# A change to a kernel

A Trainium2 kernel in raw Bass. Each change is traced through the code before it is run; then its result is given, and at the end why.

## The inputs

From the reference program:

~~~python
D_MODEL = 1024
BATCH = 1
SEQ = 512
DEPTH = 2
DEC_BATCH = 8
DEC_SEQ = 1
PAST_LEN = 1024
PAGE_SIZE = 128
N_A_LAYERS = DEPTH // 2
N_B_LAYERS = DEPTH - N_A_LAYERS
A_HEADS = 8
A_DK = D_MODEL // A_HEADS
A_DV = D_MODEL // A_HEADS
CONV_W = 4
CHUNK = 64
A_QKV = 2 * A_HEADS * A_DK + A_HEADS * A_DV
A_IN = A_QKV + A_HEADS * A_DV + 2 * A_HEADS
B_HEADS = 16
B_KV_HEADS = 4
B_HD = D_MODEL // B_HEADS
B_GROUP = B_HEADS // B_KV_HEADS
WINDOW = 128
BLOCK = 128
ROT_DIM = B_HD // 4
ROPE_THETA = 500000.0
D_FF = 2816
N_EXPERTS = 8
TOP_K = 2
D_FF_EXPERT = 1024
N_DENSE = (DEPTH + 1) // 2
N_MOE = DEPTH // 2
EPS = 1e-6
kernel_name = "yoco_gdn_swa_sink_moe_step"
~~~

The reference program's inputs, by name, type and shape:

~~~text
x_prompt: float32 [1, 512, 1024]
x_sample: float32 [8, 1, 1024]
state_conv: float32 [1, 8, 3, 3072]
state_delta: float32 [1, 8, 8, 128, 128]
cache_k_win: float32 [8, 128, 4, 64]
cache_v_win: float32 [8, 128, 4, 64]
a_norm: float32 [1, 1024]
a_w_in: float32 [1, 1024, 4112]
a_conv_w: float32 [1, 4, 3072]
a_A_log: float32 [1, 8]
a_dt_bias: float32 [1, 8]
a_o_norm: float32 [1, 128]
a_w_out: float32 [1, 1024, 1024]
kv_norm: float32 [1024]
w_kv: float32 [1024, 512]
k_norm: float32 [64]
b_norm: float32 [1, 1024]
b_w_q: float32 [1, 1024, 1024]
b_q_norm: float32 [1, 64]
b_sinks: float32 [1, 16]
b_w_o: float32 [1, 1024, 1024]
ffn_norm: float32 [2, 1024]
dense_w_gu: float32 [1, 1024, 5632]
dense_w_down: float32 [1, 2816, 1024]
moe_router: float32 [1, 1024, 8]
moe_router_b: float32 [1, 8]
moe_w_gu: float32 [1, 8, 1024, 2048]
moe_w_down: float32 [1, 8, 1024, 1024]
~~~

## The kernel

This version passes the check below. Parts that the changes do not touch are left out, as marked.

~~~python
from contextlib import ExitStack
import numpy as np
import concourse.bass as bass
from concourse import mybir
F32 = mybir.dt.float32
F32R = mybir.dt.float32r
I32 = mybir.dt.int32
ALU = mybir.AluOpType
ACT = mybir.ActivationFunctionType
AX = mybir.AxisListType.X
ds = bass.ds
D = 1024
KT = D // 128
TP, TS = 512, 8
NT = TP + TS
# ... lines 16 to 19 left out
NCH = TP // C
FF = 2816
NFF = FF // 128
NE, FE = 8, 1024
SLOTS = 160
BASE = 128
OVER = SLOTS - BASE
FAR = 65536
ROUNDS = -(-NT // SLOTS)
BH, BKV, HD = 16, 4, 64
# ... lines 30 to 35 left out
CI, CONE, CU, CHALFEYE = (128 * i for i in range(4))
# ... lines 37 to 47 left out
CFIRST = CHEAD + 16
CPAIR = CFIRST + (NCH + 1) * NE
# ... lines 50 to 57 stand in the diff
NVEC = 43
def constants():
# ... lines 60 to 65 left out
    at = i % 64
# ... lines 67 to 97 left out
    t[:, CPAIR:CPAIR + 2] = i[:, None] % BH // 8 == np.arange(2)[None, :]
    t[:TS, CLIVE] = 1.0
# ... lines 100 to 106 stand in the diff
        self.eng, self.sem, self.base, self.k = eng, sem, base, 0
    def link(self, ins):
# ... lines 109 to 116 left out
    return [ctx.enter_context(nc.sbuf_tensor(f"{name}_{part}", [128, KT, NT], F32R)) for part in ("hi", "lo")]
def placed(nc, name, shape, dt, at):
    return nc.alloc_sbuf_tensor_at(name, shape, dt, offset=at)
# ... lines 120 to 122 left out
    def sb(name, shape, dt=F32):
        c.base[name] = -(-nc.sbuf_base // 32) * 32
        return ctx.enter_context(nc.sbuf_tensor(name, shape, dt))
    c.sem = lambda name: nc.alloc_semaphore(name=name)
# ... lines 127 to 132 left out
    c.scratch = sb("scratch", [128, 2, NT])
    c.pair = sb("pair", [128, 2, NT])
    c.P = ctx.enter_context(nc.psum_tensor("P", [128, 8, 512], F32))
# ... lines 136 to 139 left out
def cols(c, at, n=128):
    return c.cst[:, at:at + n] if at < NEARLY else c.late[:, at - NEARLY:at - NEARLY + n]
# ... lines 142 to 145 left out
def load_chunk(c, sp, number, s, src, wait=True):
# ... lines 147 to 158 left out
    else:
        dst = c.w_raw[:, s, 0:k_tiles * width].rearrange("p (k f) -> p k f", k=k_tiles)
        half = k_tiles // 2
        parts = [(dst[:, 0:half], src[:, 0:half]), (dst[:, half:], src[:, half:])]
    for to, of in parts:
# ... lines 164 to 173 left out
class Stream:
# ... lines 175 to 178 left out
    def piece(self, g, raw, *split):
# ... lines 180 to 182 left out
        to = lambda ap: ap.rearrange("p (k i g d) -> p k i g d", k=KT, i=2, g=2)[:, :, :, g]
# ... lines 184 to 186 left out
    def start(self, c, sp, wait=True):
# ... lines 188 to 195 left out
    def split_hi(self, nc, c, act, i, j):
        full = 16 * self.parts
        act.wait_ge(c.raw_loaded[j % 2], i * full + (16 * self.base + full * (j // 2 + 1)))
        for g in range(self.pieces):
            raw, hi = self.piece(g, c.w_raw[:, j % 2], c.w_hi[:, j % 2])
            ins = nc.scalar.activation(hi, raw, ACT.Copy)
        ins.then_inc(c.hi_done, 1)
    def split_lo(self, nc, c, dve, i, j):
        dve.wait_ge(c.hi_done, self.number(i, j) + 1)
        for g in range(self.pieces):
            raw, hi, lo = self.piece(g, c.w_raw[:, j % 2], c.w_hi[:, j % 2], c.w_lo[:, j % 2])
            ins = nc.vector.tensor_tensor(lo, raw, hi.bitcast(F32), ALU.subtract)
        ins.then_inc(c.lo_done, 1)
def over(eng, n, body):
# ... lines 210 to 264 left out
def load_phase(nc, c, io, L, st):
    xt, rows, crow, srow, junk = L.x_tokens, L.vector_rows, L.conv_rows, L.state_rows, L.square_junk
# ... lines 267 to 270 left out
    ab_cleared, L.ab_loaded = c.sem("gate_cleared"), c.sem("gate_loaded")
    ident = cols(c, CI)
# ... lines 273 to 371 left out
    sem = lambda s: c.sem(f"in_{s}")
# ... lines 373 to 520 left out
        ins = three_products(nc, out, w_hi[:, k], w_lo[:, k], c.x_hi[:, k], c.x_lo[:, k], k == 0, k == KT - 1)
    return ins
LEVELS = (2, 4, 8, 16, 32)
HL = AH // 2
# ... lines 525 to 528 left out
        self.at = {who: 0 for who in steps}
    def done(self, ins, who, i, *steps):
        for step in steps:
# ... lines 532 to 538 left out
def delta_phase(nc, c, io, L, sp_next, early, split):
# ... lines 540 to 553 left out
    sem = lambda s: c.sem(f"delta_{s}")
# ... lines 555 to 560 left out
    L.s_stored, L.stored = s_stored, stored
    gates_pe, gates_dve = sem("gates_pe"), sem("gates_dve")
    ident, ones = cols(c, CI), cols(c, CONE)
    both = (0, 1)
    bank = lambda g, b: c.P[:, 4 * g + b].rearrange("p (h x) -> p h x", h=HL)
    half = lambda g, b, i: c.P[:, 4 * g + b, 256 * i:256 * i + 256].rearrange("p (h x) -> p h x", h=HL)
# ... lines 567 to 581 left out
    S = L.s_state
# ... lines 583 to 597 left out
    with nc.Block() as block:
# ... lines 599 to 618 left out
        def _(pool):
# ... lines 620 to 667 left out
                    chain[g].done(nc.gpsimd.tensor_tensor(big("S", g, n + 1), big("S", g, n), per_head(small("e_last", g, n)), ALU.mult),
                                  "pool", n, "S_dec")
# ... lines 670 to 691 left out
            for n in range(NCH):
                more, last = n + 1 < NCH, n == NCH - 1
# ... lines 694 to 729 left out
        def _(pe):
# ... lines 731 to 738 left out
            def blocks(to, lhs, rhs):
# ... lines 740 to 776 left out
            def first(g, n):
# ... lines 778 to 914 left out
            for n in range(NCH):
                more, last = n + 1 < NCH, n == NCH - 1
# ... lines 917 to 989 left out
        def _(act):
# ... lines 991 to 1084 left out
            for n in range(NCH):
                more, last = n + 1 < NCH, n == NCH - 1
# ... lines 1087 to 1132 left out
        def _(dve):
# ... lines 1134 to 1167 left out
            def first(g, n):
# ... lines 1169 to 1233 left out
            def sample_pads():
                dve.wait_ge(s_cleared, 3)
                for i, part in enumerate((1, 0)):
                    to = pads[i].rearrange("p (h b) j -> p h (b j)", b=TS)[:, :, ::TS + 1]
# ... lines 1238 to 1290 left out
            for n in range(NCH):
                more, last = n + 1 < NCH, n == NCH - 1
# ... lines 1293 to 1377 left out
        self.nc, self.c, self.st = nc, c, st
# ... lines 1379 to 1464 left out
def gate_up_tensor(nc, c, pe, number, at, ready, gate_read, up_read, j, norm=None):
# ... lines 1466 to 1478 left out
def dense_phase(nc, c, io, inward, st_gu, st_down, sp_next, L, onward, nxt, sems):
# ... lines 1480 to 1482 left out
    with nc.Block() as block:
# ... lines 1484 to 1500 left out
        def _(pe):
# ... lines 1502 to 1509 left out
            def down(i, last):
# ... lines 1511 to 1597 left out
class ExpertChunks:
    def __init__(self, c, raw, hi, lo):
        self.raw, self.hi, self.lo = raw, hi, lo
# ... lines 1601 to 1609 left out
        self.at = {what: m for m, what in enumerate(order)}
    def source(self, io, m):
        kind, e, q = self.order[m]
        if kind == "down":
            return io["moe_w_down"][0][e][q * 128:(q + 1) * 128]
        half = slice(0, FE) if kind == "gate" else slice(FE, 2 * FE)
# ... lines 1616 to 1620 left out
    def split_hi(self, nc, act, r, m):
# ... lines 1622 to 1624 left out
        nc.scalar.activation(self.hi[m % 6], self.raw[s], ACT.Copy).then_inc(self.hi_done, 1)
    def split_lo(self, nc, dve, r, m):
        dve.wait_ge(self.hi_done, r * self.n + (m + 1))
        dve.wait_ge(self.used, r * self.n + (m + 3))
        nc.vector.tensor_tensor(self.lo[m % 6], self.raw[m % len(self.raw)], self.hi[m % 6].bitcast(F32),
                                ALU.subtract).then_inc(self.lo_done, 1)
    def wait_used(self, eng, r, m):
        eng.wait_ge(self.used, r * self.n + (m + 9))
# ... lines 1633 to 1639 stand in the diff
     counted, slots_ready, g_diff, g_exp, picked, indexed, index_ready, rel_ready) = (sem(s) for s in
        ("h_turned", "h_copied", "h_squared", "gained", "logits_ready", "ms_ready", "root_ready", "rstd_ready", "hs_ready",
         "hs_stored", "own", "chosen_ready", "counted", "slots_ready", "g_diff", "g_exp", "picked", "indexed", "index_ready",
         "rel_ready"))
    (round_open, passed, x_turned, x_scaled, xo_done, x_hi_done, x_lo_done, sg_done, f_done, f_turned, f_hi_done, f_lo_done,
     fo_done, y_act, y_dve, near_in, summed, stored) = (sem(s) for s in
        ("round_open", "passed", "x_turned", "x_scaled", "xo_done", "x_hi_done", "x_lo_done", "sg_done", "f_done", "f_turned",
         "f_hi_done", "f_lo_done", "fo_done", "y_act", "y_dve", "near_in", "summed", "stored"))
# ... lines 1648 to 1654 stand in the diff
    y_stored = [sem("y_stored0"), sem("y_stored1")]
    far_in = [sem(f"far_in{n}") for n in range(NCH + 1)]
    NB = NCH + 1
    blocks = [(n, 128 if n < NCH else TS) for n in range(NB)]
# ... lines 1659 to 1671 left out
    xr_over = [x_lo[0:OVER, (2 + e) * D:(3 + e) * D] for e in range(2)]
    x_f = c.pair[:].rearrange("p a t -> p (a t)")[:, 0:D]
    near = [x_lo[:, n * D:(n + 1) * D] for n in range(NCH)] + [x_f[0:TS]]
# ... lines 1675 to 1683 stand in the diff
    of_group = lambda b: c.P[b * OVER:(b + 1) * OVER, 6, 0:256]
    place_bank = (4, 0, 2, 6, 4)
    wide = lambda bank: c.P[:, bank:bank + 2]
    flat2 = lambda ap: ap.rearrange("p (b f) -> p b f", b=2)
    gain = c.vec[:, VF + 8:VF + 8 + KT].unsqueeze(2)
    ident = cols(c, CI)
    n_tiles = KT
    lg, one, two, cand, tmp, chosen, past, comb, slots, kept, rel = (L.r_work[:, i] for i in range(11))
# ... lines 1692 to 1698 left out
    with nc.Block() as block:
        @block.sync
        def _(sp):
            st.rest(c, sp)
            bound = sp.alloc_register("sp_rounds")
            with sp.Fori(0, bound) as r:
                sp.sem_inc(round_open, 1)
                def store_y(e):
                    done = y_stored[e % 2]
                    sp.wait_ge(y_act, r * (NE - 1) + (e + 1))
                    sp.sem_inc(passed, 1)
                    sp.wait_ge(y_dve, r * (NE - 1) + (e + 1))
                    sp.sem_inc(passed, 1)
                    base = r * (NE * SLOTS) + e * SLOTS
                    sp.dma_start(ys[ds(base, BASE)], y_rows[e % 2][:, 0:D]).then_inc(done, 16)
                    for b in range(4):
                        sp.dma_start(ys[ds(base + BASE, OVER), b * 256:(b + 1) * 256],
                                     y_rows[e % 2][b * OVER:(b + 1) * OVER, D:D + 256]).then_inc(done, 16)
# ... lines 1717 to 1724 left out
                for n, rows in blocks:
                    sp.wait_ge(summed, r * NB + (n + 1))
                    sp.sem_inc(passed, 1)
                    to = io["y_prompt"][0, n * 128:(n + 1) * 128] if n < NCH else io["y_sample"].rearrange("b s d -> (b s) d")
# ... lines 1729 to 1734 left out
        def _(pool):
            pool.wait_ge(hs_stored, 16 * NB)
            bound = pool.alloc_register("pool_rounds")
            with pool.Fori(0, bound) as r:
# ... lines 1739 to 1749 left out
                def read_table():
                    of_slot = slot_tokens[ds(r * (NE * SLOTS), NE * SLOTS)].rearrange("(e s) w -> s e w", e=NE)
                    pool.wait_ge(table_out, r * (32 * NB) + 32 * NB)
                    pool.sem_inc(passed, 1)
                    pool.dma_start(L.index[:, 2:NE], of_slot[0:BASE, 2:NE, 0], allow_slow_non_contiguous=True).then_inc(table_in, 16)
                    pool.dma_start(L.index[0:OVER, NE + 2:2 * NE], of_slot[BASE:SLOTS, 2:NE, 0], allow_slow_non_contiguous=True).then_inc(table_in, 16)
                    pool.wait_ge(table_in, r * 32 + 32)
                    pool.sem_inc(passed, 1)
                for e in range(2):
                    pool.wait_ge(index_ready, r * 4 + (2 * e + 1))
                    pool.sem_inc(passed, 1)
                    gather_x(e)
                    pool.wait_ge(index_ready, r * 4 + (2 * e + 2))
                    pool.sem_inc(passed, 1)
                    gather_over(e)
                pool.wait_ge(slots_ready, 1)
                for row_of in (L.lo_row, L.hi_row):
                    for n, rows in blocks:
                        pool.indirect_dma_start(out=slot_tokens[:, :],
# ... lines 1769 to 1781 stand in the diff
                    gather_x(e)
                    gather_over(e)
                pool.wait_ge(xo_turned, r * NE + NE)
                pool.sem_inc(passed, 1)
                for done, n, past_ones in ((y_stored[0], 320, 240), (y_stored[1], 240, 240)):
                    pool.wait_ge(done, r * n + past_ones)
                    pool.sem_inc(passed, 1)
# ... lines 1789 to 1791 left out
                pool.sem_inc(passed, 1)
                for n, rows in blocks:
                    gather_y(far[n], L.hi_row, n, rows, far_in[n])
                for n, rows in blocks:
                    pool.wait_ge(far_in[n], r * 16 + 16)
                    pool.sem_inc(passed, 1)
                pool.wait_ge(near_in, r * (16 * NB) + 16 * NB)
                pool.sem_inc(passed, 1)
                load_bound(pool, bound)
        @block.tensor
        def _(pe):
            pe.sem_inc(w.used, 8)
# ... lines 1804 to 1814 left out
            def turn_and_score(g):
# ... lines 1816 to 1818 left out
                for n, rows in blocks:
                    to = c.P[:, 4, n * 128:(n + 1) * 128] if n < NCH else c.P[0:rows, 5, 0:128]
# ... lines 1821 to 1839 left out
            def index(e, bank, picks):
                pe.wait_ge(picked, picks)
                for first, many, to in ((0, BASE, bank), (BASE, OVER, bank - 1)):
                    for n, rows in blocks:
                        ins = pe.matmul(c.P[0:many, to, 0:2], L.pick_hi[0:rows, e, n, first:first + many],
                                        L.token_hi[0:rows, n], start=(n == 0), stop=(n == NCH))
                    ins.then_inc(indexed, 1)
            index(0, 5, 1)
            bound = pe.alloc_register("pe_rounds")
            with pe.Fori(0, bound) as r:
# ... lines 1850 to 1869 left out
                def products(kind, e, p, bank, over, at, hi, lo, extra):
                    pair = (2 * p, 2 * p + 1)
# ... lines 1872 to 1895 left out
                    else:
                        more(False)
                        base(True)
# ... lines 1899 to 1907 stand in the diff
                            ins = pe.matmul(c.P[b * OVER:(b + 1) * OVER, over, 0:256], fo[:, t % 2, t // 2 * OVER:(t // 2 + 1) * OVER],
# ... lines 1909 to 1915 stand in the diff
                                ins = pe.matmul(c.P[:, bank + b], a[:, t], x[:, b * 512:(b + 1) * 512],
                                                start=False, stop=(t == KT - 1 and a is lo))
                            if b:
# ... lines 1919 to 1924 stand in the diff
                        for y, done in ((last_over_hi, over_hi_done), (last_over_lo, over_lo_done)):
                            if n == 0:
                                pe.wait_ge(done, r * 4 + 4)
                            pe.matmul(c.P[0:rows, place_bank[n] + b], spread_over[:, n * 128:n * 128 + rows], y[:, at],
# ... lines 1929 to 1938 left out
                def down(e, p, bank, over, hi, lo, fo):
# ... lines 1940 to 1943 left out
                for e in range(NE):
# ... lines 1945 to 1960 left out
                    for p in range(4):
                        for _ in project("up", e, p, 2, 256):
                            if p == 0:
                                pe.wait_ge(sg_done, r * NE + (e + 1))
                        if p == 1 and e < NE - 1:
# ... lines 1966 to 1974 stand in the diff
                                    pe.wait_ge(xo_done, r * NE + (e + 2))
                            if e == NE - 1 and p == 1:
                                turn_f(e, 0, 6)
# ... lines 1978 to 1987 stand in the diff
                pe.sem_inc(passed, 1)
# ... lines 1989 to 1992 left out
                for n in range(2, NB):
                    if n == NCH:
                        pe.wait_ge(summed, r * NB + 1)
                        pe.sem_inc(passed, 1)
# ... lines 1997 to 2001 left out
        def _(act):
# ... lines 2003 to 2035 left out
            with act.Fori(0, bound) as r:
# ... lines 2037 to 2039 left out
                def high_first(at, n):
                    act.wait_ge(x_scaled, r * (NE + 1) + n)
                    nc.scalar.activation(xg_hi[0][:, at], of_k(x_f)[:, at], ACT.Copy).then_inc(x_hi_done, 1)
                def high_f(e, bank, to):
                    act.wait_ge(f_turned, r * NE + (e + 1))
                    nc.scalar.activation(to.rearrange("p (b t) s -> p b (t s)", b=2), wide(bank), ACT.Copy).then_inc(f_hi_done, 1)
# ... lines 2046 to 2050 left out
                for m in range(w.n):
                    kind, e, q = w.order[m]
# ... lines 2053 to 2058 left out
                    if kind == "down" and q == KT - 1 and e < NE - 1:
# ... lines 2060 to 2062 left out
                        nc.scalar.activation(y_rows[e % 2][:, 0:512], c.P[:, 4], ACT.Copy).then_inc(y_act, 1)
                    if kind == "down" and q == KT - 1 and e == NE - 1:
                        act.wait_ge(over_cleared, r + 1)
                        act.wait_ge(last_over, r + 1)
                        for b in range(4):
                            nc.scalar.activation(diagonal(last_over_hi, b), of_group(b), ACT.Copy).then_inc(over_hi_done, 1)
                        act.wait_ge(last_bank, r + 1)
                        nc.scalar.activation(last_y_hi[:, 0:512], c.P[:, 2], ACT.Copy).then_inc(last_hi, 1)
                        w.wait_used(act, r, m)
                        nc.scalar.activation(last_y_hi[:, 512:D], c.P[:, 3], ACT.Copy).then_inc(last_hi, 1)
                    if m + AHEAD < w.n:
                        w.split_hi(nc, act, r, m + AHEAD)
                    if (kind, q) == ("gate", 3) and e:
# ... lines 2076 to 2081 stand in the diff
        @block.vector
        def _(dve):
            chain = Chain(dve, own)
            tt = lambda to, a, b, op: chain.link(nc.vector.tensor_tensor(to, a, b, op))
            ts = lambda to, a, s0, s1, *ops: chain.link(nc.vector.tensor_scalar(to, a, s0, s1, *ops))
            stt = lambda to, a, s, b, o0, o1: chain.link(nc.vector.scalar_tensor_tensor(to, a, s, b, o0, o1))
# ... lines 2088 to 2092 left out
            nc.vector.tensor_tensor(L.router[:], L.router[:], gain.broadcast_to([128, KT, NE]), ALU.mult).then_inc(gained, 1)
# ... lines 2094 to 2133 left out
            dve.sem_inc(chosen_ready, 1)
# ... lines 2135 to 2137 left out
            dve.sem_inc(chosen_ready, 1)
            nc.vector.tensor_tensor(g2, m2, m1, ALU.subtract).then_inc(g_diff, 1)
            count = c.P[:, 7, 0:NB * NE]
            dve.wait_ge(counted, 1)
            tt(flat(slots), count, cols(c, CFIRST, NB * NE), ALU.add)
            ts(flat(cand), count, float(SLOTS), None, ALU.is_gt)
            for r in range(2, ROUNDS):
                stt(flat(cand), count, float(SLOTS * r), flat(cand), ALU.is_gt, ALU.add)
# ... lines 2146 to 2152 stand in the diff
                                        rel[:, :, e:e + 1].broadcast_to(shape), ALU.is_equal).then_inc(picked, 1)
            def take_index(e, bank, done):
                dve.wait_ge(indexed, done)
                nc.vector.tensor_copy(L.index[:, e:e + 1], c.P[:, bank, 0:1]).then_inc(index_ready, 1)
                dve.wait_ge(indexed, done + 1)
                nc.vector.tensor_copy(L.index[0:OVER, NE + e:NE + e + 1], c.P[0:OVER, bank - 1, 0:1]).then_inc(index_ready, 1)
# ... lines 2159 to 2177 left out
            dve.wait_ge(hs_ready, NB)
            dve.wait_ge(slots_ready, 1)
            nc.vector.tensor_copy(left, L.rounds[:])
# ... lines 2181 to 2216 stand in the diff
                    nc.vector.scalar_tensor_tensor(L.h_tok[0:rows, n], near[n][0:rows], g_lo[0:rows, n:n + 1], L.h_tok[0:rows, n],
                                                   ALU.mult, ALU.add).then_inc(near_added, 1)
                def add_far(n, rows):
                    dve.wait_ge(far_in[n], r * 16 + 16)
                    dve.wait_ge(near_added, r * NB + (n + 1))
                    nc.vector.scalar_tensor_tensor(L.h_tok[0:rows, n], far[n], g_hi[0:rows, n:n + 1], L.h_tok[0:rows, n],
                                                   ALU.mult, ALU.add).then_inc(far_added, 1)
                def add_last(n, rows):
                    dve.wait_ge(placed_rows, r * NB + (n + 1))
                    dve.wait_ge(far_added, r * NB + (n + 1))
# ... lines 2227 to 2230 left out
                def low_x(e):
                    dve.wait_ge(x_turned, r * (2 * NE) + (2 * e + 2))
                    nc.vector.tensor_tensor(of_k(x_f), wide(0).rearrange("p b (k s) -> p (b k) s", k=4),
                                            gain.broadcast_to([128, KT, BASE]), ALU.mult).then_inc(x_scaled, 1)
                    over_x(e)
                def over_x(e):
                    dve.wait_ge(xo_turned, r * NE + (e + 1))
                    nc.vector.tensor_tensor(L.xo[:, e % 2], c.P[:, 7, 256:512].rearrange("p (k s) -> p k s", k=KT),
                                            gain.broadcast_to([128, KT, OVER]), ALU.mult).then_inc(xo_done, 1)
# ... lines 2240 to 2243 left out
                def low_f(e, bank, over, hi, lo, fo):
                    dve.wait_ge(f_hi_done, r * NE + (e + 1))
                    rows = lambda ap: ap.rearrange("p (b t) s -> p b (t s)", b=2)
                    nc.vector.tensor_tensor(rows(lo), wide(bank), rows(hi.bitcast(F32)), ALU.subtract).then_inc(f_lo_done, 1)
                    nc.vector.tensor_copy(fo, c.P[:, over, 256:512]).then_inc(fo_done, 1)
# ... lines 2249 to 2269 left out
                for m in range(w.n):
                    kind, e, q = w.order[m]
# ... lines 2272 to 2285 left out
                    if (kind, q) == ("gate", 4) and e:
                        low_f(e - 1, 4, 7, L.f_hi[:], L.f_lo[:], fo_t.rearrange("p u s -> p (u s)"))
                    if kind == "up" and e < NE - 1:
                        if q == 3:
# ... lines 2290 to 2304 stand in the diff
                for b in range(4):
                    dve.wait_ge(over_hi_done, r * 4 + (b + 1))
# ... lines 2307 to 2313 left out
                for n in range(NB):
                    if n + 1 < NB:
                        add_far(*blocks[n + 1])
                    add_last(*blocks[n])
                dve.wait_ge(indexed, r * 4 + 4)
# ... lines 2319 to 2325 stand in the diff
AUX = ("k_sum0", "k_sum1", "cache0", "cache1", "v", "k_turn0", "k_turn1", "q0", "k_rows", "q1", "q2", "q3", "q4", "q5", "q6", "q7")
AUX_AT = {(2, 0): "k_sum0", (2, 1): "k_sum1", (3, 0): "cache0", (3, 1): "cache1", (4, 0): "v", (4, 1): "k_turn0", (5, 0): "k_turn1",
# ... lines 2328 to 2341 left out
def score(nc, c, pe, L, i):
    blk, j, _ = place_of(i)
    keys = 128 * tiles_of(i)
    to = score_bank(c, i)
# ... lines 2346 to 2355 left out
        self.nc, self.c, self.L = nc, c, L
# ... lines 2357 to 2367 left out
        nc, L = self.nc, self.L
# ... lines 2369 to 2385 left out
def project_phase(nc, c, io, inward, other, st_kv, st_q, nxt, sp_next, L):
    sem = lambda s: c.sem(f"kvq_{s}")
# ... lines 2388 to 2390 left out
    L.sinks_ready, L.cache_stored, L.v_in, L.r_in = sem("sinks_ready"), sem("cache_stored"), v_in, small_in
    L.weights = Weights(nc, c, L)
    L.turned_q = turned
    L.scored, mask_ready, L.one_q, blank = sem("scored"), sem("mask_ready"), sem("one_q"), sem("blank")
# ... lines 2395 to 2404 left out
    ident = cols(c, CI)
# ... lines 2406 to 2685 left out
def attend_parts(nc, c, L):
    sem = lambda s: c.sem(f"attend_{s}")
# ... lines 2688 to 2696 left out
    at, blocks = place_of, tiles_of
    keys = lambda i: 128 * blocks(i)
    half = lambda g: slice(g * HD, g * HD + HD)
    out = lambda u: c.P[:, 6 + u % 2].rearrange("p (t q) -> p t q", t=GQ)
    x_at = lambda u: (slice(None), slice(4 * (u % 2), 4 * (u % 2) + 4), slice(u // 2 * 128, u // 2 * 128 + 128))
    ident = cols(c, CI)
    kT, pT, new_pT, p, st = L.k_turned, L.old_probs_t, L.new_probs_t, L.one_probs, L.one_stat
# ... lines 2704 to 2707 left out
    def on_tensor(pe):
# ... lines 2709 to 2761 left out
        def one_turn_back():
            pe.wait_ge(one_picked, 1)
            pe.transpose(a[:, 0:128], p[:, 0:128], ident).then_inc(one_ready, 1)
# ... lines 2765 to 2773 left out
    def on_scalar(act):
        def take_turned(i):
            act.wait_ge(turned, i + 1)
            if i >= 2:
                act.wait_ge(valued, i - 1)
            nc.scalar.activation(L.probs_t[:, i % 2, 0], c.P[:, 4], ACT.Copy).then_inc(placed_act, 1)
        def high(u):
            act.wait_ge(valued, 2 * u + 2)
            nc.scalar.activation(c.x_hi[x_at(u)], out(u), ACT.Copy).then_inc(out_hi, 1)
# ... lines 2783 to 2786 left out
        def one_copy():
            act.wait_ge(one_ready, 2)
            nc.scalar.activation(pT[:].rearrange("p (b w) -> p b w", b=2)[:, :, 0:128].rearrange("p b (c r) -> p b c r", c=4)[:, :, :, 0:BH],
                                 a[:, 0:128].rearrange("p (c b h) -> p b c h", c=4, b=2), ACT.Copy).then_inc(one_copied, 1)
            nc.scalar.activation(new_pT[0:TS], b2[0:TS, 0:128], ACT.Copy).then_inc(one_copied, 1)
        def one_high():
            act.wait_ge(one_ready, 4)
            for g in range(2):
# ... lines 2795 to 2805 stand in the diff
                high(i // 2 - 1)
# ... lines 2807 to 2868 left out
def decoder_step(nc, io):
# ... lines 2870 to 2875 left out
    down = io["dense_w_down"][0].rearrange("(s k p) n -> s p k n", s=2, p=128)
    s_down = Stream(s_gu.end, 2 * KT, lambda i, j: down[j, :, :, ds(i * 128, 128)])
# ... lines 2878 to 2881 left out
    s_o = Stream(s_q.end, 4, lambda i, j: [w_o[g][:, :, :, ds(i * 512 + j * 256, 256)] for g in range(2)], parts=4)
# ... lines 2883 to 2889 stand in the diff
        L = Layer()
        def alloc(ctx, tag="", **shapes):
            return [ctx.enter_context(nc.sbuf_tensor(name + tag, shape, F32R if name.endswith(("_hi", "_lo")) else F32))
                    for name, shape in shapes.items()]
        nothing = lambda sp: None
        with ExitStack() as layer_a:
# ... lines 2896 to 2933 left out
            with ExitStack() as ctx:
# ... lines 2935 to 2944 left out
                over = [placed(nc, f"over_{w}", [128, n, 512], F32, c.base[w])
                        for w, n in (("w_hi", 8), ("w_lo", 8), ("scratch", 2), ("pair", 2))]
                w_hi, w_lo, scratch, pair = ([b[:, i] for i in range(n)] for b, n in zip(over, (8, 8, 2, 2)))
# ... lines 2948 to 2989 left out
        L.router, L.r_bias = alloc(whole, router=[128, KT, NE], r_bias=[128, NE])
        cosg_at = -(-nc.sbuf_base // 32) * 32
        L.cosg, L.rotg = alloc(whole, cosg=[128, NT], rotg=[128, 128])
# ... lines 2993 to 3007 left out
        with ExitStack() as ctx:
# ... lines 3009 to 3031 left out
            (L.raw_more, L.more_hi, L.more_lo, L.h_tok, L.hs, L.xo, L.f_hi, L.f_lo, L.pick_hi, L.token_hi, L.r_work, L.r_stat,
             L.r_sum, L.table) = alloc(
                 ctx, "_moe", raw_more=[128, 2, CHUNK], more_hi=[128, CHUNK], more_lo=[128, CHUNK], h_tok=[128, NCH + 1, D],
                 hs=[128, NCH + 1, D], xo=[128, 2, KT, OVER], f_hi=[128, FE // 128, BASE],
                 f_lo=[128, FE // 128, BASE], pick_hi=[128, 2, NCH + 1, SLOTS], token_hi=[128, NCH + 1, 2], r_work=[128, 11, NCH + 1, NE],
                 r_stat=[128, 9, NCH + 1], r_sum=[128, NCH + 1, KT], table=[128, 1])
            L.token_ids = placed(nc, "token_ids", [128, NCH + 1, WIDE], I32, cosg_at)
# ... lines 3039 to 3045 stand in the diff
        "moe_w_gu", "moe_w_down", "constants"]
_OUTS = [("y_prompt", (1, TP, D)), ("y_sample", (TS, 1, D)), ("new_conv_prompt", (1, 1, 3, NQKV * 128)),
# ... lines 3048 to 3051 left out
def kernel(**inputs):
# ... lines 3053 to 3056 left out
    arrays, io = {}, {}
    given = {**inputs, **constants()}
    for name in _INS:
        a = _np.ascontiguousarray(given[name])
        arrays[f"in_{name}_dram"] = a
        io[name] = nc.dram_tensor(f"in_{name}_dram", a.shape, F32, kind="ExternalInput").ap()
    for i, (name, shape) in enumerate(_OUTS):
        io[name] = nc.dram_tensor(f"out_{i}_dram", shape, F32, kind="ExternalOutput").ap()
# ... lines 3065 to 3067 left out
~~~

## The check

Each version is built for the chip and then run in the instruction-level simulator with its race detector on. The run must end, and the outputs must be finite and agree with the reference within bounds. A version can fail by a data race, a semaphore race, a deadlock, NaN or inf, wrong values, a read of memory that it has not written, or a refusal by the build. The simulator fills memory that was never written with NaN and refuses most reads of bytes that still belong to an earlier tile.

## Change 1, to the kernel above

~~~diff
--- before.py
+++ after.py
@@ -50,8 +50,7 @@
 CLIVE = CPAIR + 2
 CIOTA = CLIVE + 1
 CTOK = CIOTA + SLOTS
-COVER = CTOK + NCH + 1
-NCST = COVER + 1
+NCST = CTOK + NCH + 1
 CLEVEL = NCST
 NALL = CLEVEL + 6 * 64
 VA, VKV, VB, VF, VO, VK, VQ = 0, 8, 16, 24, 40, 41, 42
@@ -100,7 +99,6 @@
     t[:, CFIRST:CFIRST + (NCH + 1) * NE] = np.tile(SLOTS * np.arange(NE) - 1, NCH + 1)[None, :]
     t[:, CIOTA:CIOTA + SLOTS] = np.arange(SLOTS)[None, :]
     t[:, CTOK:CTOK + NCH + 1] = i[:, None] + 128 * np.arange(NCH + 1)[None, :]
-    t[:, COVER] = BASE + i % OVER
     return {"constants": t}
 class Chain:
     def __init__(self, eng, sem, base=0):
@@ -1633,7 +1631,8 @@
     def last(self, kind, e):
         return self.at[kind, e, KT - 1]
 AHEAD = 5
-def out_and_expert_phase(nc, c, io, L, st, xs, ys, slot_tokens, rel_table):
+NEAR_AT = [("up", NE - 1, 4), ("down", NE - 2, 1), ("down", NE - 1, 4), ("down", NE - 1, 5), ("down", NE - 1, 6)]
+def out_and_expert_phase(nc, c, io, L, st, xs, ys, slot_tokens):
     sem = lambda s: c.sem(f"moe_{s}")
     b_ready, added = sem("b_ready"), sem("added")
     (h_turned, h_copied, h_squared, gained, logits_ready, ms_ready, root_ready, rstd_ready, hs_ready, hs_stored, own, chosen_ready,
@@ -1648,7 +1647,7 @@
     x_loaded = [sem("x_loaded0"), sem("x_loaded1")]
     xo_loaded, xo_turned = [sem("xo_loaded0"), sem("xo_loaded1")], sem("xo_turned")
     table_out, table_in = sem("table_out"), sem("table_in")
-    rel_now, rel_out, rel_in, spread_done = sem("rel_now"), sem("rel_out"), sem("rel_in"), sem("spread_done")
+    last_picked, last_turned, spread_done = sem("last_picked"), sem("last_turned"), sem("spread_done")
     last_bank, last_over, over_cleared, over_hi_done, over_lo_done, last_hi, last_lo, placed_rows = (sem(s) for s in
         ("last_bank", "last_over", "over_cleared", "over_hi_done", "over_lo_done", "last_hi", "last_lo", "placed_rows"))
     gate_step, near_added, far_added = sem("gate_step"), sem("near_added"), sem("far_added")
@@ -1675,9 +1674,9 @@
     far = [L.hs[0:rows, n] for n, rows in blocks]
     fo_t = c.scratch[:].rearrange("p a t -> p (a t)")[:, 0:256].rearrange("p (u s) -> p u s", u=2)
     of_k = lambda ap: ap.rearrange("p (k s) -> p k s", k=KT)
-    flat_pick = lambda e: L.pick_hi[:, e].rearrange("p n s -> p (n s)")[:, 0:NT]
-    spread_base, spread_over = flat_pick(1), flat_pick(0)
-    rel_rows = c.scratch[:].rearrange("p a t -> p (a t)")[:, 256:256 + NB * 128]
+    picks = L.pick_hi[:].rearrange("p e n s -> p (e n s)")
+    pick_last = picks[:, 0:NB * 256].rearrange("p (n s) -> p n s", n=NB)
+    spread_base, spread_over = picks[:, 0:NT], picks[:, NT:2 * NT]
     last_y_hi, last_y_lo = (xg[part][1].rearrange("p k s -> p (k s)") for part in range(2))
     last_over_hi, last_over_lo = (part[:].rearrange("p k s -> p (k s)") for part in (L.f_hi, L.f_lo))
     diagonal = lambda ap, b: ap[b * OVER:(b + 1) * OVER, b * 256:(b + 1) * 256]
@@ -1769,13 +1768,6 @@
                                                 out_offset=bass.IndirectOffsetOnAxis(ap=row_of[0:rows, n:n + 1], axis=0),
                                                 in_=L.token_ids[0:rows, n], in_offset=None).then_inc(table_out, 16)
                 read_table()
-                pool.wait_ge(rel_now, r + 1)
-                pool.sem_inc(passed, 1)
-                pool.dma_start(rel_table.rearrange("o (n p) -> p (o n)", p=128), rel[:, :, NE - 1],
-                               allow_slow_non_contiguous=True).then_inc(rel_out, 16)
-                pool.wait_ge(rel_out, r * 16 + 16)
-                pool.sem_inc(passed, 1)
-                pool.dma_start(rel_rows, rel_table.broadcast_to([128, NB * 128])).then_inc(rel_in, 16)
                 for e in range(2, NE):
                     pool.wait_ge(xo_turned, r * NE + (e - 1))
                     pool.sem_inc(passed, 1)
@@ -1899,9 +1891,9 @@
                         yield
                 def project(kind, e, p, bank, at):
                     return products(kind, e, p, bank, 6, at, xg_hi[e % 2], xg_lo[e % 2], lambda t: L.xo[:, e % 2, t])
-                def last_pair(bank, over, hi, lo, fo):
-                    pair = (KT - 2, KT - 1)
-                    for t in pair:
+                def last_half(bank, over, hi, lo, fo):
+                    half = range(KT // 2, KT)
+                    for t in half:
                         m = w.at["down", NE - 1, t]
                         pe.wait_ge(w.lo_done, r * w.n + (m + 1))
                         for b in range(4):
@@ -1909,7 +1901,7 @@
                                             w.raw[m % 8][:, b * 256:(b + 1) * 256], start=False, stop=(t == KT - 1))
                     ins.then_inc(last_over, 1)
                     for b in range(2):
-                        for t in pair:
+                        for t in half:
                             m = w.at["down", NE - 1, t]
                             w_hi, w_lo = w.hi[m % 6], w.lo[m % 6]
                             for a, x in ((hi, w_hi), (hi, w_lo), (lo, w_hi)):
@@ -1919,6 +1911,13 @@
                                 ins.then_inc(w.used, 1)
                         if b == 0:
                             ins.then_inc(last_bank, 1)
+                def turn_last():
+                    pe.wait_ge(last_picked, r + 1)
+                    for n, rows in blocks:
+                        for first, bank, at in ((0, 0, 256), (128, 1, 384)):
+                            to = c.P[:, bank, n * 128:(n + 1) * 128] if n < NCH else c.P[:, 7, at:at + rows]
+                            ins = pe.transpose(to, pick_last[0:rows, n, first:first + 128].bitcast(F32), ident[0:rows, 0:rows])
+                    ins.then_inc(last_turned, 1)
                 def place_over(n, rows):
                     for b in range(2):
                         at = slice(b * 512, (b + 1) * 512)
@@ -1966,9 +1965,14 @@
                             if e:
                                 pe.wait_ge(fo_done, r * NE + e)
                             turn_x(e + 1)
+                        if p == 1 and e == NE - 1:
+                            pe.wait_ge(fo_done, r * NE + e)
+                            turn_last()
                     if e:
                         pe.wait_ge(f_lo_done, r * NE + e)
                         pe.wait_ge(fo_done, r * NE + e)
+                        if e == NE - 1:
+                            pe.wait_ge(spread_done, r + 1)
                         for p in range(4):
                             for _ in down(e - 1, p, 4, 7, L.f_hi, L.f_lo, fo_t):
                                 if p == 0 and e < NE - 1:
@@ -1978,10 +1982,10 @@
                 pe.wait_ge(f_lo_done, r * NE + NE)
                 pe.wait_ge(fo_done, r * NE + NE)
                 last = (2, 6, xg_hi[0], xg_lo[0], L.xo[:, 0].rearrange("p k s -> p (k s)").rearrange("p (u s) -> p u s", u=2))
-                for p in range(3):
+                for p in range(2):
                     for _ in down(NE - 1, p, *last):
                         pass
-                last_pair(*last)
+                last_half(*last)
                 pe.wait_ge(y_act, r * (NE - 1) + (NE - 1))
                 pe.wait_ge(y_dve, r * (NE - 1) + (NE - 1))
                 pe.wait_ge(spread_done, r + 1)
@@ -2076,6 +2080,12 @@
                         high_f(e - 1, 4, L.f_hi[:])
                     if (kind, q) == ("up", 3) and e < NE - 1:
                         high_x(e + 1)
+                    if (kind, e, q) == ("up", NE - 1, 5):
+                        act.wait_ge(last_turned, r + 1)
+                        for to, bank, at in ((spread_base, 0, 256), (spread_over, 1, 384)):
+                            nc.scalar.activation(to[:, 0:TP], c.P[:, bank], ACT.Copy)
+                            ins = nc.scalar.activation(to[:, TP:NT], c.P[:, 7, at:at + TS], ACT.Copy)
+                        ins.then_inc(spread_done, 1)
                     if (kind, e, q) == ("down", NE - 2, 3):
                         high_f(NE - 1, 0, xg_hi[0])
                 load_bound(act, bound)
@@ -2146,7 +2156,6 @@
             stt(slots, cand, float(SLOTS * (NE - 1)), slots, ALU.mult, ALU.add)
             stt(tmp, chosen, float(FAR), slots, ALU.mult, ALU.add)
             stt(flat(rel), flat(tmp), -float(FAR + 1), cols(c, CFIRST, NB * NE), ALU.add, ALU.subtract)
-            dve.sem_inc(rel_now, 1)
             def pick(e):
                 shape = [128, NB, SLOTS]
                 nc.vector.tensor_tensor(L.pick_hi[:, e % 2], cols(c, CIOTA, SLOTS).unsqueeze(1).broadcast_to(shape),
@@ -2181,36 +2190,44 @@
             bound = dve.alloc_register("dve_rounds")
             with dve.Fori(0, bound) as r:
                 GATE_STEPS = 15
-                def gates():
-                    count = 0
-                    def step(ins):
-                        nonlocal count
-                        count += 1
-                        ins.then_inc(gate_step, 1)
-                        dve.wait_ge(gate_step, r * GATE_STEPS + count)
-                    two_in = lambda to, a, b, op: step(nc.vector.tensor_tensor(to, a, b, op))
+                gate_count = 0
+                def step(ins):
+                    nonlocal gate_count
+                    gate_count += 1
+                    ins.then_inc(gate_step, 1)
+                    dve.wait_ge(gate_step, r * GATE_STEPS + gate_count)
+                two_in = lambda to, a, b, op: step(nc.vector.tensor_tensor(to, a, b, op))
+                def share_gates():
                     dve.wait_ge(g_exp, 1)
                     step(nc.vector.tensor_scalar(m1, g2, 1.0, None, ALU.add))
                     step(nc.vector.reciprocal(m1, m1))
                     two_in(m2, g2, m1, ALU.mult)
                     two_in(lg, one, per_e(m1), ALU.mult)
                     two_in(cand, two, per_e(m2), ALU.mult)
+                def gates_of_rows():
                     two_in(comb, lg, cand, ALU.add)
                     two_in(cand, tmp, per_e(hi_slot), ALU.is_equal)
                     two_in(lg, chosen, cand, ALU.subtract)
                     two_in(lg, lg, comb, ALU.mult)
                     two_in(cand, cand, comb, ALU.mult)
+                def gates_in_last_round():
                     step(nc.vector.tensor_reduce(g_lo, lg, AX, ALU.add))
                     step(nc.vector.tensor_reduce(g_hi, cand, AX, ALU.add))
                     step(nc.vector.tensor_scalar(is_last, left, 1.0, None, ALU.is_equal))
                     step(nc.vector.tensor_scalar(g_lo, g_lo, is_last, None, ALU.mult))
                     step(nc.vector.tensor_scalar(g_hi, g_hi, is_last, None, ALU.mult))
-                    assert count == GATE_STEPS
-                def spread():
-                    dve.wait_ge(rel_in, r * 16 + 16)
-                    nc.vector.tensor_scalar(spread_base, rel_rows[:, 0:NT], cols(c, CTOK, 1), None, ALU.is_equal)
-                    nc.vector.tensor_scalar(spread_over, rel_rows[:, 0:NT], cols(c, COVER, 1), None, ALU.is_equal)\
-                        .then_inc(spread_done, 1)
+                def pick_last_base():
+                    shape = [128, NB, 128]
+                    nc.vector.tensor_tensor(pick_last[:, :, 0:128], cols(c, CIOTA, 128).unsqueeze(1).broadcast_to(shape),
+                                            rel[:, :, NE - 1:NE].broadcast_to(shape), ALU.is_equal)
+                def pick_last_over():
+                    shape = [128, NB, OVER]
+                    for b in range(4):
+                        at = 128 + b * OVER
+                        ins = nc.vector.tensor_tensor(pick_last[:, :, at:at + OVER],
+                                                      cols(c, CIOTA + BASE, OVER).unsqueeze(1).broadcast_to(shape),
+                                                      rel[:, :, NE - 1:NE].broadcast_to(shape), ALU.is_equal)
+                    ins.then_inc(last_picked, 1)
                 def add_near(n, rows):
                     if n == 0:
                         dve.wait_ge(near_in, r * (16 * NB) + 16 * NB)
@@ -2290,15 +2307,21 @@
                             low_x(e + 1)
                         if q == 4:
                             lower_x(e + 1)
-                    if (kind, e, q) == ("gate", 2, 5):
-                        spread()
-                    if (kind, e, q) == ("gate", 3, 5):
-                        gates()
-                    if (kind, e, q) == ("down", NE - 2, KT - 1):
+                    if (kind, e, q) == ("up", 2, 6):
+                        share_gates()
+                    if (kind, e, q) == ("up", 3, 6):
+                        gates_of_rows()
+                    if (kind, e, q) == ("up", 4, 6):
+                        gates_in_last_round()
+                    if (kind, e, q) == ("up", 5, 6):
+                        pick_last_base()
+                    if (kind, e, q) == ("up", 6, 6):
+                        pick_last_over()
+                    if (kind, e, q) == ("down", NE - 1, 3):
                         nc.vector.memset(last_over_hi.bitcast(F32), 0.0)
                         nc.vector.memset(last_over_lo.bitcast(F32), 0.0).then_inc(over_cleared, 1)
-                    if (kind, e) == ("down", NE - 2) and q < NB:
-                        add_near(*blocks[q])
+                    if (kind, e, q) in NEAR_AT:
+                        add_near(*blocks[NEAR_AT.index((kind, e, q))])
                     if (kind, e, q) == ("down", NE - 2, 4):
                         low_f(NE - 1, 0, 6, xg_hi[0], xg_lo[0], L.xo[:, 0].rearrange("p k s -> p (k s)"))
                 add_far(*blocks[0])
@@ -2319,7 +2342,6 @@
                 nc.vector.tensor_scalar(left, left, -1.0, None, ALU.add)
                 nc.vector.tensor_scalar(flat(rel), flat(rel), -float(NE * SLOTS), None, ALU.add).then_inc(rel_ready, 1)
                 dve.wait_ge(rel_ready, r + 1)
-                dve.sem_inc(rel_now, 1)
                 pick(0)
                 take_index(0, 5, r * 4 + 5)
                 load_bound(dve, bound)
@@ -2795,11 +2817,11 @@
                 nc.scalar.activation(by_tile(c.x_hi, g), of_one(g), ACT.Copy).then_inc(one_hi, 1)
         one_weigh()
         for i in range(N):
+            take_turned(i)
             if i + 2 < N:
                 weights.weigh(act, i + 2)
             if i == 3:
                 one_high()
-            take_turned(i)
             if i == 0:
                 one_copy()
             if i >= 3 and i % 2:
@@ -2883,7 +2905,6 @@
     xs = nc.dram_tensor("token_rows", [NT, D], F32).ap()
     ys = nc.dram_tensor("expert_out", [ROUNDS * NE * SLOTS, D], F32).ap()
     slot_tokens = nc.dram_tensor("slot_tokens", [ROUNDS * NE * SLOTS, WIDE], I32).ap()
-    rel_table = nc.dram_tensor("rel_table", [1, (NCH + 1) * 128], F32).ap()
     with ExitStack() as whole:
         c = shared_buffers(nc, whole)
         before = nc.snapshot_sems()
@@ -3039,7 +3060,7 @@
             L.rounds = ctx.enter_context(nc.sbuf_tensor("rounds", [128, 1], I32))
             L.index = ctx.enter_context(nc.sbuf_tensor("index", [128, 2 * NE], I32))
             L.lo_row, L.hi_row = (ctx.enter_context(nc.sbuf_tensor(f"{x}_row", [128, NCH + 1], I32)) for x in ("lo", "hi"))
-            out_and_expert_phase(nc, c, io, L, s_o, xs, ys, slot_tokens, rel_table)
+            out_and_expert_phase(nc, c, io, L, s_o, xs, ys, slot_tokens)
 _INS = ["x_prompt", "x_sample", "state_conv", "state_delta", "cache_k_win", "cache_v_win", "a_norm", "a_w_in",
         "a_conv_w", "a_A_log", "a_dt_bias", "a_o_norm", "a_w_out", "kv_norm", "w_kv", "k_norm", "b_norm", "b_w_q",
         "b_q_norm", "b_sinks", "b_w_o", "ffn_norm", "dense_w_gu", "dense_w_down", "moe_router", "moe_router_b",
~~~

### Trace

1. Hunks in order.
 - `COVER` goes; `NCST` drops one column.
 - `NEAR_AT` is added; `rel_table`, `rel_now`, `rel_out`, `rel_in` go; `last_picked`, `last_turned` come.
 - `pick_last` comes as a view of `L.pick_hi`, and `spread_base`, `spread_over` move to other columns of it; `rel_rows` goes.
 - Pool loses the `rel_table` round trip.
 - PE: `last_pair` becomes `last_half` (chunks 4..7); `turn_last` writes banks 0, 1 and 7; new waits on `fo_done`, `spread_done`.
 - ACT copies banks 0, 1, 7 into the spreads at `("up", 7, 5)`.
 - DVE: gates split in three, two pick steps, memsets moved to `("down", 7, 3)`, `add_near` respread.
 - Attention ACT loop: `take_turned(i)` moves before `weigh`.

2. Views. `pick_hi` is `[128, 2, 5, 160]`, 1600 columns. `pick_last` takes 5*256 = 1280, `spread_base` 0:520, `spread_over` 520:1040. All fit, and the spreads overlap `pick_last`. Can ACT overwrite a pick still to be transposed? ACT waits `last_turned >= r + 1`, set on the tenth and last transpose. The Trainium skill's TensorE page states that matmuls complete in program order, so all ten reads are over.

3. Values. `rel` is the slot in expert e's range for this round. Base pick column s for token t is `rel == s`; transposed, partition s, column t, which equals the old comparison against `CTOK` column 0 (the partition number). The over pick at `128 + 32*b + j` compares with iota 128+j; transposed, partition 32b+j holds `rel == 128+j`, equal to the old `COVER = BASE + i % OVER`. Block n=4 reads `0:8` partitions and gives `[128, 8]`, copied to columns 512:520. Every one of the 520 columns of both spreads is written.

4. Operand legality. The transposes read SBUF through `.bitcast(F32)` with an fp32 identity and write fp32 PSUM. ACT reads PSUM and writes F32R SBUF, as `high_f` does. Bank 0 and 1 outputs end at column 512; bank 7 uses 256:264 and 384:392. Nothing crosses a bank.

5. Are banks 0, 1 and 7 free at `up` p=1 of e=7? Up uses bank 2, 3 and over bank 6. At p=0 PE waits `sg_done >= r*8 + 8`, so the gate banks are free, as they must be for `turn_x` at the same point for e<7, which fills `wide(0)`. For bank 7, `fo_done >= r*8 + 7` follows `low_f(6, 4, 7, ...)`, the last reader of 256:512. Could the y rows of expert 5 in columns 0:256 still be read by an engine? DVE and ACT copy y at `("down", 5, 7)`, and bank 4 is refilled by turning f of expert 6 before that `low_f`; the turning's own wait lines are left out. The printed `fo_done` is later than all of that.

6. After the turn: PE's next writers of banks 0 and 7 are `down(6, ..., 4, 7)` and `turn_f(7, 0, 6)`. Both stand after `pe.wait_ge(spread_done, r + 1)`. Transposes with `first_mm` clear bank 7's bits, but the over group of down(6) opens only afterwards. During the ACT reads PE is in banks 2, 3 and 6, so no same-bank access remains.

7. Deadlock through `spread_done`? ACT at `("up",7,5)` has already issued `split_hi(m + 5)`, covering down 6 chunk 2. PE at p=1 waits `last_picked`, set by DVE at `("up",6,6)`, and `fo_done` from `("gate",7,4)`; both precede in DVE's order. DVE never waits on `spread_done`. No cycle.

8. Gates: 5 + 5 + 5 steps = 15 = `GATE_STEPS`, so round r ends at 15(r+1). Steps wait on each result. Intermediates `lg`, `cand`, `m1`, `m2`, `comb` lie between up 2 and up 4 unreused by any printed line. `g_lo` is final at up 4, before `add_near(0)` at up 7.

9. `add_near(0)` waits `near_in` at `("up",7,4)`, four chunks earlier than at `("down",6,0)`. Can it come? Pool passes after `y_stored[0] >= r*320 + 240` and `y_stored[1] >= r*240 + 240`: experts 0..5. Expert 5's copies sit at `("down",5,7)`, before gate 7. SP's placement of `store_y(5)` is left out; with an eight-slot raw ring SP can run several chunks past DVE's stop. The near buffers `x_lo` and `x_f` stay live until `("down",7,6)`; next-round gathers need `index_ready` from DVE, issued after that. `near_added` still counts n in order 0..4.

10. `last_half`: it releases chunks 4..7 of the last down only during b=1. Split of chunk 7 waits `used >= m + 3`, meaning chunks up to m-6 = down 7 chunk 1 are consumed; p=0 and p=1 consume 0..3. Chunks 4..7 occupy four of six slots. `last_over` and `last_bank` rise once per round. ACT reads bank 2 after `last_bank` and bank 3 only after `wait_used(m)`, i.e. `used >= m + 9`, past the last product. `start=False` adds to groups opened at p=0. It closes.

11. Memsets of `f_hi`, `f_lo` move later, to down 7 chunk 3, after down(6) has been read out in DVE's order at `("down",6,7)` (that DVE line is left out). ACT waits `over_cleared` at `("down",7,7)`, later. No DVE wait ahead of the memsets depends on that ACT step.

12. `pick_hi` reuse. Index matmuls of picks 0 and 1 are done before `take_index` returns, and the gathers for e=1 depend on that, so up 5 is well past. At round end `pick(0)` covers 0:800, over both spreads; `add_last` has waited `placed_rows` for all n, so PE's reads are finished. `rel` is lowered after that also, after the DVE picks.

13. Attention. `take_turned(i)` waits `turned >= i + 1` and `valued >= i - 1`. Does turning i need `weigh(i + 2)`? At i=0, weights 0 and 1 exist already, since the loop starts weighing at 2. Blocks 0 and 1 need nothing later, and block 2's weights are issued at trip 0. PE's loop order is left out; a PE wait for `weigh(i+2)`, or at i=3 for `one_high`, ahead of turn i would hang. No printed line shows such a wait.

14. Removed `passed` increments: printed code only increments it. Removed `rel_*` semaphores leave no printed waiter. `COVER`'s only reader, `spread`, is gone.

15. Forecast: the riskiest new access is ACT's overwrite of `pick_last` and its reading of banks 0, 1 and 7; `last_turned` and PE's early `spread_done` wait close it. The residual risk is a hang in the attention reorder or around `near_in`, neither shown. A pass is expected.

Verdict before the run: it passes the check (chance of passing: 77 in 100).

### Result

The version passed the check. It also gave the right result on a Trainium2 chip.

## Why change 1 passed

A near version failed with a data race:

~~~text
PsumBankConflict: PSUM bank conflict (core 0): PE WRITE(P) and the earlier Activation READ(P) both use PSUM bank 7, partitions 0-31, and nothing orders them: the earlier instruction is Activation instruction #891 and engine PE is only synchronized with Activation instructions through #886.
Prior Instruction I-16100 : ACT Activation out=[dt.float32r@pick_hi_moe_set+1032:[[1600, 128], [1, 8]]] in=[dt.float32@P_set+3968:[[4096, 128], [1, 8]], 0, 1, 0] func=ActivationFunctionType.Copy  update:S[moe_spread_done]++1
[cut]
~~~

From that version to this one:

~~~diff
--- before.py
+++ after.py
@@ -1972,4 +1972,6 @@
                         pe.wait_ge(f_lo_done, r * NE + e)
                         pe.wait_ge(fo_done, r * NE + e)
+                        if e == NE - 1:
+                            pe.wait_ge(spread_done, r + 1)
                         for p in range(4):
                             for _ in down(e - 1, p, 4, 7, L.f_hi, L.f_lo, fo_t):
@@ -1977,5 +1979,4 @@
                                     pe.wait_ge(xo_done, r * NE + (e + 2))
                             if e == NE - 1 and p == 1:
-                                pe.wait_ge(spread_done, r + 1)
                                 turn_f(e, 0, 6)
                 pe.wait_ge(f_lo_done, r * NE + NE)
~~~

The place most easily broken is bank 7. `turn_last` puts the two eight-column pieces of the last block there (`at` 256 and 384), ACT copies them out at `("up", NE - 1, 5)`, and the next tensor work that writes the bank is `down(e - 1, p, 4, 7, ...)`, whose over part is bank 7. In the passing version `pe.wait_ge(spread_done, r + 1)` stands before that whole `for p in range(4)` loop, and ACT raises `spread_done` on its last copy, so PE enters the bank after every read.

In the near version the same wait stood inside the loop, under `p == 1`, ahead of `turn_f(e, 0, 6)`. That guarded bank 0 but let the earlier products of `down` start. The message's read fits: output offset 1032 = 520 + 512 in `pick_hi`, input 3968 = 7 * 512 + 384, which is the final copy of `spread_over`, the one that increments `moe_spread_done`. The message gives the PE side only as a write to bank 7, partitions 0-31, and its instruction line is cut; the only PE work between the two places of the wait is `down` at p = 0 and p = 1, whose over part is bank 7. `f_lo_done` and `fo_done` come from DVE work done before these copies, so they cannot stand in.

The deciding rule is in the message, and the Trainium skill's PSUM page agrees: two engines on one bank and quadrant need an order, whichever columns they touch.

The trace in hindsight. The forecast was right. Step 6 decided it: it put both later PE writers, `down(6, ..., 4, 7)` and `turn_f(7, 0, 6)`, behind the one wait, and the near version's message confirms that bank 7 needed it before `down`, not only before `turn_f`. Step 7's chunk count holds too: `split_hi` at `m + 5` from up 7 chunk 5 reaches down 6 chunk 2. Step 5 rested on left-out lines for the turning of f, step 9 for the placing of `store_y(5)`, step 11 for the DVE readout, and step 13 for the PE attention loop. The clean run settles, for these inputs, the doubts about a hang in steps 9 and 13.

To carry over. When small results are parked in spare columns of a PSUM bank, find the next TensorE write to any column of that bank and check that the wait on the readers stands before it, not merely before the next write to the other banks read with it.
